# A change to a kernel

A Trainium2 kernel in raw Bass. Each change is traced through the code before it is run; then its result is given, and at the end why.

## The inputs

From the reference program:

~~~python
D_MODEL = 1024
BATCH = 1
SEQ = 512
DEPTH = 2
GRID_W = 64
CTX_LEN = 256
Q_BLOCK = 128
EPS = 1e-6
ROPE_BASE = 10000.0
H_A = 8
Q_LORA = 384
KV_LORA = 256
NOPE_A = 64
ROPE_A = 32
V_A = 64
H_B = 4
DH_B = 64
V_B = 2 * DH_B
D_FF = 2816
CONV_W = 3
QKV_B = H_B * 2 * DH_B
IN_W = Q_LORA + KV_LORA + ROPE_A + 3 * QKV_B + 2 * D_MODEL
N_EVEN = (DEPTH + 1) // 2
N_ODD = DEPTH // 2
POOL_WINDOWS = (2, 4, 8, 16)
POOL_GROUPS = 4
POOL_WIDTH = D_MODEL // 2
POOL_GDIM = POOL_WIDTH // POOL_GROUPS
SGU_GROUPS = 4
SGU_WIDTH = D_MODEL // 2
SGU_GDIM = SGU_WIDTH // SGU_GROUPS
SGU_CHUNK = 128
EVEN_IN = POOL_WIDTH + 2 * SGU_WIDTH
EVEN_MIX = POOL_WIDTH + SGU_WIDTH
NSA_HEADS = 8
NSA_KV_GROUPS = 2
NSA_HPG = NSA_HEADS // NSA_KV_GROUPS
NSA_HEAD_DIM = 64
NSA_WIDTH = NSA_HEADS * NSA_HEAD_DIM
NSA_KV_WIDTH = NSA_KV_GROUPS * NSA_HEAD_DIM
CMP_BLOCK = 32
CMP_STRIDE = 16
CMP_HIDDEN = 128
SEL_BLOCK = 64
SEL_TOPK = 16
WINDOW = 512
FORCE_SCORE = 1.0e4
ROPE_THETA = 500000.0
def setup_inputs(seed=0):
    out = dict(first_inputs(seed))
    for name, value in second_inputs(seed + 1).items():
        if name != "x":
            out[name + "_2"] = value
    return out
def setup_inputs(seed=0):
    import zlib
    import numpy as np
    out = dict(_drawn_inputs(seed))
    spreads = {}
    factors = {'g_mix': 8.0,
     'g_ffn': 3.745,
     'g_q': 8.0,
     'g_kv': 8.0,
     'lam_q1': 7.201,
     'lam_k1': 8.0,
     'lam_q2': 6.692,
     'lam_k2': 7.873,
     'g_sub': 8.0,
     'conv_b': 8.0,
     'ev_sgu_ln_b_2': 6.504,
     'od_cmp_k_pos_2': 8.0}
    for name, (base, spread) in spreads.items():
        noise = np.random.default_rng([zlib.crc32(name.encode()), seed]).standard_normal(out[name].shape)
        drawn = base * np.exp(spread * noise) if base else spread * noise
        out[name] = __import__('jax').numpy.asarray(drawn.astype(out[name].dtype))
    for name, factor in factors.items():
        out[name] = (out[name] * factor).astype(out[name].dtype)
    return out
~~~

## The kernel

This version passes the check below. Parts that the changes do not touch are left out, as marked.

~~~python
import itertools
import math
from contextlib import ExitStack
import numpy as np
from concourse import mybir
P = 128
D = 1024
DC = D // P
N_LAT, N_CTX = 512, 256
N_TOK = N_LAT + N_CTX
CTX, LAT = (0, N_CTX), (N_CTX, N_TOK)
DEPTH = 2
# ... lines 13 to 24 left out
Z_GB = Z_GA + D
# ... lines 26 to 28 left out
TT = T2 // P
# ... lines 30 to 33 left out
NSA_ROPE, NSA_THETA = NSA_D // 4, 500000.0
RET_H, RET_D, RET_THETA = 4, 128, 10000.0
O_Q = 0
O_KC, O_VC, O_KS, O_VS, O_KW, O_VW = (512 + 128 * i for i in range(6))
O_GT = 512 + 768
O_RQ = O_GT + 3 * NSA_H
# ... lines 40 to 46 stand in the diff
F32 = mybir.dt.float32
I32 = mybir.dt.int32
F32R = mybir.dt.float32r
SLOT = 2048
N_SLOTS = 2
HALF_FC = FC // 2
# ... lines 53 to 56 left out
def blocks_of(name):
    def step(start, end, width):
        return [[(a, min(a + width, end))] for a in range(start, end, width)]
    if name == "w_ada":
        return step(0, 6 * D, 256)
    if name == "w_in":
# ... lines 63 to 66 left out
        return blocks + [[(Z_GA + a, Z_GA + a + P), (Z_GB + a, Z_GB + a + P)] for a in range(0, D, P)]
# ... lines 68 to 96 left out
    nk, at, out = ROWS[name] // P, 0, []
    for _ in range(LAYERS[name]):
# ... lines 99 to 108 left out
    at, out = 0, {}
# ... lines 110 to 113 left out
C1, NV1 = columns(VEC1)
# ... lines 115 to 123 left out
        self.sem, self.name, self.step, self.count, self.at = sem, name, step, 0, {}
# ... lines 125 to 128 left out
        self.at[key] = self.count
# ... lines 130 to 133 left out
    def wait_ge(self, signal, *key):
        if signal.known is None:
            return
        self.wait_count(signal.sem, signal.name, signal.known[key] * signal.step)
# ... lines 138 to 143 left out
        self.name, self.views, self.signals = name, views, signals
# ... lines 145 to 147 left out
    def take(self, queue, *key, place=None):
        i = self.n % len(self.views) if place is None else place
        self.n += place is None
        assert key not in self.where, (self.name, key)
        if self.held[i] is not None and self.given_back is not None:
            name, event = self.given_back[self.held[i]]
            queue.wait_ge(self.signals[name], *event)
        self.held[i] = key
        self.where[key] = i
        return self.views[i]
    def at(self, *key):
        return self.views[self.known[key] if self.known else 0]
    def back(self, key, signal, *event):
        self.given[key] = signal.name, event
        return signal(*event)
    def also(self, key, signal, *event):
        self.given[key] = signal.name, event
class Turns:
    def __init__(self, items):
        self.items, self.n = items, 0
    def next(self):
        self.n += 1
        return self.items[(self.n - 1) % len(self.items)]
class Layout:
    def __init__(self, arena, start, end):
        self.arena, self.at, self.end = arena, start, end
# ... lines 174 to 202 left out
        for half in range(2):
# ... lines 204 to 209 left out
        for half in range(2):
# ... lines 211 to 229 left out
def head_items(layer, engine):
# ... lines 231 to 233 left out
    first = {i: x for x, (i, c) in enumerate(slots) if c == 0}
# ... lines 235 to 256 left out
    start, at = [], 0
# ... lines 258 to 268 left out
        lo = scored.get(2 * per_head * (n - 1) - 1, -1) + 1 if n > 1 else 0
        hi = scored[2 * per_head * n] - 1
        for i, step in enumerate(steps):
            plan[lo + i * (hi - lo) // len(steps)]["pieces"].append(step)
    gates = [[] for _ in slots]
# ... lines 274 to 296 left out
        out.extend((what, y) for at, y in ob.get(what, ()) if at == x)
# ... lines 298 to 330 left out
def build(nc, dram, out, book):
    with ExitStack() as ctx:
# ... lines 333 to 335 left out
        ws = ctx.enter_context(nc.sbuf_tensor("split_weights", [P, N_SLOTS * 2 * SLOT], F32R))
        ws = ws[:, :].rearrange("p (i s n) -> p i s n", i=N_SLOTS, s=2)
# ... lines 338 to 353 left out
            s = Signal(ctx.enter_context(nc.semaphore(name)), name, book, step)
            signals[name] = s
            return s
        def buffers(name, views):
            b = Buffers(name, views, book, signals)
            rings.append(b)
# ... lines 360 to 366 stand in the diff
            errands.append(what)
        product = signal("product")
        turned = signal("turned")
        copied = signal("copied")
        squared = signal("squared")
        logged = signal("logged")
        rooted = signal("rooted")
        h_hi = signal("h_hi")
# ... lines 375 to 381 left out
        h_lo = signal("h_lo")
        halves_sum = signal("halves_sum")
        w_lo = signal("w_lo")
        scaled = signal("scaled")
# ... lines 386 to 392 left out
        dotted = signal("ada_dotted")
        modded = signal("modded")
# ... lines 395 to 405 left out
        c_in, ident_in, wide_in, vec_in, lam_in, const_in = (
            load(n) for n in ("c", "ident", "wide", "vec", "lam", "const"))
        small_in = load("vec2")
        first_in = [load(f"first_{b}") for b in range(8)]
        x_in = {(c, s): load(f"x_{c}_{s[0]}") for s in (LAT, CTX) for c in (0, 4)}
# ... lines 411 to 419 left out
        raw = [common(SLOT) for _ in range(N_SLOTS)]
        ident, ones = common(P), common(P)
        stats = common(n_stat, 6)
        silu_c = common(DC, 2)
        eps_col, both_gain, both_eps = common(1), common(DC), common(1)
        wide_at = common.at
        wide = common(2, D)
# ... lines 427 to 429 left out
        rstd = rstd_all.rearrange("p (a b) -> p a b", a=2)
        vec2 = common(DEPTH, NV2)
        vecx = common(NV2X)
        vec = common(DEPTH, NV1)
# ... lines 434 to 436 left out
        X = lay(DC, N_TOK)
# ... lines 438 to 440 left out
        mods = [lay(6 * DC, 2) for _ in range(2)]
        gain = lay(2, DC, 2)
        lam_s = lay(DEPTH, 5)
        gsub_s = lay(DEPTH)
        region = lay.at
        assert region <= hid_at
        def h_part(k, a, b):
            return HS[:, 0, k, a:b], HS[:, 1, k, a:b]
# ... lines 449 to 453 left out
        def vc(l, name, j=0):
            return vec[:, l, C1[name][0] + j:C1[name][0] + j + 1]
        def mod(l, g, c, s):
            return mods[l][:, g * DC + c, s:s + 1]
# ... lines 458 to 481 left out
        def act_prepare():
# ... lines 483 to 488 left out
            if i >= N_SLOTS and book:
                act.wait_ge(product, *book["ended"][blocks[i - N_SLOTS]])
            act.wait_ge(raw_in[raw_slot(key)], *key)
            act.e.activation(ws[:, i % N_SLOTS, 0, 0:nk * w], raw_view(key), ACT.Copy).then_inc(*w_hi(*key))
        def dve_prepare():
# ... lines 494 to 499 left out
            i = block_no[key] % N_SLOTS
            dve.wait_ge(w_hi, *key)
            dve.e.tensor_tensor(ws[:, i, 1, 0:nk * w], raw_view(key), ws[:, i, 0, 0:nk * w].bitcast(F32),
                                ALU.subtract).then_inc(*w_lo(*key))
# ... lines 504 to 512 left out
        def mm(dst, pairs):
            n = len(pairs)
            for i, (a, b) in enumerate(pairs):
                ins = pe.e.matmul(dst, a, b, start=i == 0, stop=i == n - 1)
            return ins
        def mm3(dst, pairs, gates=()):
            n = len(pairs)
            for i, (a, b) in enumerate(pairs):
                if gates:
                    pe.wait_ge(*gates[i])
                pe.e.matmul(dst, a[0], b[0], start=i == 0, stop=False)
# ... lines 524 to 532 stand in the diff
                    a, b = pairs[k]
                    pe.e.matmul(dst, a[0], b[0], start=k == 0, stop=False)
                    pe.e.matmul(dst, a[0], b[1], start=False, stop=False)
                    last.append(pe.e.matmul(dst, a[1], b[0], start=False, stop=k == n - 1))
            return last
        ROOTS, SILU, SIGMOID, GELU = ("natural_log_exp_and_others", "silu_and_others", "sigmoid_and_others",
# ... lines 539 to 541 left out
        def act_square(site, s, c, view, **more):
            row = rows.take(act, site, s, c)[:, 0:view.shape[-1]]
            act.e.activation(row, view, ACT.Square, **more).then_inc(*squared(site, s, c))
        def pe_square(site, s, c, n, w, which):
            pe.wait_ge(squared, site, s, c)
            if c == 0:
                banks.take(pe, site, s, place=6 + which)
            ps = banks.views[6 + which]
            pe.e.matmul(ps[:, 0:w], ones, rows.at(site, s, c)[:, 0:w], start=c == 0, stop=c == n - 1).then_inc(
                *rows.back((site, s, c), product, "square", site, s, c))
        def act_square_summed(site, s, c, n, w, which, view, **more):
            if c == 0:
                act.e.activation(rstd[:, which, 0:w], view, ACT.Square, **more).then_inc(*squared(site, s, c))
            else:
                act_square(site, s, c, view, **more)
        def pool_square_summed(site, s, c, n, w, which):
            if 0 < c < n - 1:
                acc = rstd[:, which, 0:w]
# ... lines 560 to 562 left out
                pool.e.tensor_tensor(acc, acc, rows.at(site, s, c)[:, 0:w], ALU.add).then_inc(
                    *rows.back((site, s, c), pooled, site, s, c))
        def pe_square_summed(site, s, n, w, which):
            pe.wait_ge(pooled, site, s, n - 2)
            pe.wait_ge(squared, site, s, n - 1)
            ps = banks.take(pe, site, s, place=6 + which)
            pe.e.matmul(ps[:, 0:w], ones, rstd[:, which, 0:w], start=True, stop=False)
            pe.e.matmul(ps[:, 0:w], ones, rows.at(site, s, n - 1)[:, 0:w], start=False, stop=True).then_inc(
                *rows.back((site, s, n - 1), product, "square", site, s, n - 1))
        def act_log(site, s, n, w, which, width):
            act.wait_ge(product, "square", site, s, n - 1)
            act.e.activation(rstd[:, which, 0:w], banks.at(site, s)[:, 0:w], ACT.Ln, bias=eps_col,
                             scale=1.0 / width).then_inc(*banks.back((site, s), logged, site, s))
        def act_root(site, s, w, which):
            act.wait_ge(logged, site, s)
            act.e.activation(rstd[:, which, 0:w], rstd[:, which, 0:w], ACT.Exp, scale=-0.5).then_inc(*rooted(site, s))
        scratch = Layout(arena, region, arena_n)
        first_w = [scratch(SLOT) for _ in range(8)]
        junk = scratch(D)
# ... lines 582 to 584 left out
        lam_inits = [0.8 - 0.6 * math.exp(-0.3 * l) for l in range(DEPTH)]
        STREAMS = (LAT, CTX)
        def tokens_of(l):
            return slice(LAT[0] if l == DEPTH - 1 else 0, N_TOK)
        def mine(l):
            return STREAMS[:1] if l == DEPTH - 1 else STREAMS
# ... lines 591 to 660 stand in the diff
                        if before:
                            dve.wait_ge(dotted, *before)
                        before = ("first", b, j, s)
                        dve.e.tensor_tensor_reduce(
                            junk, first_w[b][:, j * D:(j + 1) * D], wide[:, s, :], 1.0, 0.0, ALU.mult, ALU.add,
                            mods[0][:, 2 * b + j, s:s + 1]).then_inc(*dotted(*before))
            dve.wait_ge(lam_in, "k")
# ... lines 668 to 687 stand in the diff
                    v = mods[l][:, g * DC:(g + 1) * DC, s]
                    a = C1["b_ada"][0] + g * DC
                    dve.e.tensor_tensor(v, v, vec[:, l, a:a + DC], ALU.add).then_inc(*modded("bias", l, g, s))
        def dve_gain(l, which, g, gname, streams):
            a = C1[gname][0]
            for s in range(streams):
                dve.wait_ge(modded, "bias", l, g, s)
                dve.e.scalar_tensor_tensor(
                    out=gain[:, which, :, s], in0=mods[l][:, g * DC:(g + 1) * DC, s], scalar=1.0,
                    in1=vec[:, l, a:a + DC], op0=ALU.add, op1=ALU.mult).then_inc(*modded("gain", l, which, s))
        mod_y = {which: buffers(f"mod_{which}", v) for which, v in
# ... lines 699 to 727 stand in the diff
        head_lay = Layout(arena, half_n0, arena_n)
        CQ = head_lay(2, Q_LORA // P, N_TOK, words=split_words)
        CKV = head_lay(2, KV_LORA // P, N_TOK, words=split_words)
        QH, KH = (head_lay(2, 2, N_TOK, words=split_words) for _ in range(2))
        wide_rows = Layout(arena, head_lay.at, arena_n)
        PR = head_lay(3, N_TOK)
        PT = [head_lay(2, 4 * P, words=split_words) for _ in range(2)]
        spare = Layout(arena, wide_at, wide_at + 2 * D)
# ... lines 736 to 739 left out
        KT = wide_rows(N_LAT)
# ... lines 741 to 751 left out
        GS = x_lay(4, N_LAT)
        kr, kr2 = slice(NOPE_A, NOPE_A + ROPE_A), slice(NOPE_A + ROPE_A, P)
        LATENTS = (("cq", CQF, CQ, ((0, 0, 2), (1, 2, 1)), "g_q"), ("ckv", CKVF, CKV, ((2, 0, 2),), "g_kv"))
        def latent_streams(l, name):
            return mine(l) if name == "cq" else STREAMS
        def pe_latents(l):
            for name, dst, _, parts, _ in LATENTS:
                n = dst.shape[1]
                squares = []
                for blk, m0, mn in parts:
                    w = pe_block("w_in", l, blk)
                    side = [(l, name, m, LAT) for m in range(mn)] if blk == 0 else []
# ... lines 764 to 772 stand in the diff
                                ps = banks.take(pe, "latent", l, name, m0 + m, s, place=turn6.next())
                                mm3(ps[:, 0:s[1] - s[0]], [(w(k, m * P, (m + 1) * P), h_part(k, *s)) for k in range(DC)],
                                    h_gates(l, 0, s)).then_inc(*product("latent", l, name, m0 + m, s))
                            if len(squares) >= len(latent_streams(l, name)):
                                pe_square(*squares.pop(0))
                            squares.append(((name, l), s, m0 + m, n, s[1] - s[0], i))
                    pe_ends(("w_in", l, blk), "latent", l, name, m0 + mn - 1, latent_streams(l, name)[-1])
                for q in squares:
                    pe_square(*q)
            w = pe_block("w_in", l, 3)
            for s in STREAMS:
                ps = banks.take(pe, "kr", l, s, place=turn6.next())
                mm3(ps[:, 0:s[1] - s[0]], [(w(k, 0, P), h_part(k, *s)) for k in range(DC)]).then_inc(*product("kr", l, s))
            pe_ends(("w_in", l, 3), "kr", l, CTX)
        def act_latents(l):
            for name, dst, split, parts, _ in LATENTS:
                n = dst.shape[1]
                for blk, m0, mn in parts:
                    act_prepare()
                    for m in range(m0, m0 + mn):
                        for s in latent_streams(l, name):
                            act.wait_ge(product, "latent", l, name, m, s)
                            act.e.activation(dst[:, m, s[0]:s[1]], banks.at("latent", l, name, m, s)[:, 0:s[1] - s[0]],
                                             ACT.Copy).then_inc(
                                *banks.back(("latent", l, name, m, s), copied, name, l, m, s))
                            act.wait_ge(copied, name, l, m, s)
                            act_square((name, l), s, m, dst[:, m, s[0]:s[1]])
                for i, s in enumerate(latent_streams(l, name)):
                    act.wait_ge(*((h_lo, l, 0, CTX, DC - 1) if name == "cq" else (normed, "cq", l, 2, mine(l)[-1])))
# ... lines 802 to 811 left out
            act.wait_ge(product, "kr", l, CTX)
            act.e.activation(KRF[kr, CTX[0]:CTX[1]], banks.at("kr", l, CTX)[kr, 0:N_CTX], ACT.Copy,
                             scale=kc("scale_a")[kr, :]).then_inc(*banks.back(("kr", l, CTX), copied, "kr", l, CTX))
            act.wait_ge(roped, l, "kr")
            act.wait_ge(copied, "kr", l, CTX)
# ... lines 817 to 820 left out
            act.wait_ge(const_in)
            act.e.activation(rot_r, kc("rot_b"), ACT.Copy).then_inc(*w_half("rot_b", l))
        a_scale = float(np.float32((NOPE_A + ROPE_A) ** -0.5))
        def dve_latents(l):
            for name, dst, split, parts, gname in LATENTS:
# ... lines 826 to 828 left out
                for i, s in enumerate(latent_streams(l, name)):
                    dve.wait_ge(rooted, (name, l), s)
# ... lines 831 to 834 left out
                for s in latent_streams(l, name):
                    for m in range(n):
                        hi, lo = (split[:, j, m, s[0]:s[1]] for j in range(2))
                        dve.wait_ge(w_half, name, l, m, s)
                        dve.e.tensor_tensor(lo, dst[:, m, s[0]:s[1]], hi.bitcast(F32), ALU.subtract).then_inc(
# ... lines 840 to 849 left out
            dve.e.tensor_tensor(KRF[kr, lat], KRF[kr, lat], KT[kr, :], ALU.add).then_inc(*roped(l, "kr"))
            for b in range(2):
                for at in (kr, kr2):
                    dve.wait_ge(w_half, "kr", l, b, kr.start)
                    dve.e.scalar_tensor_tensor(out=KH[at, b, 1, :], in0=KRF[kr, :], scalar=1.0 / a_scale,
                                               in1=KH[kr, b, 0, :].bitcast(F32), op0=ALU.mult, op1=ALU.subtract).then_inc(
# ... lines 856 to 890 left out
        def pe_gate(l, m, s, g, w, place):
            n = s[1] - s[0]
            ps = banks.take(pe, "gate", l, m, s, g, place=place)
            mm3(ps[:, 0:n], [(w(k, g * P, (g + 1) * P), h_part(k, *s)) for k in range(DC)]).then_inc(
                *product("gate", l, m, s, g))
            pe_ends(("w_in", l, 6 + H_B + m), "gate", l, m, s, g)
        def pe_heads(l):
# ... lines 898 to 907 left out
            for item in head_items(l, "pe"):
# ... lines 909 to 931 left out
                elif what == "v_b":
# ... lines 933 to 936 left out
                    mm3(ps[:, 0:256], [(h_part(k, t * P, (t + 1) * P), w_v(k, 0, 256)) for k in range(DC)]).then_inc(
                        *product("v_b", l, b, t))
                    pe_ends(("w_in", l, 4 + b), "v_b", l, b, t)
                elif what == "b_qk":
# ... lines 941 to 944 left out
                    mm3(ps[:, 0:s[1] - s[0]], [(w_qk(k, g * P, (g + 1) * P), h_part(k, *s)) for k in range(DC)]).then_inc(
# ... lines 946 to 1006 left out
                elif what == "values":
# ... lines 1008 to 1019 left out
                    for x in range(2):
                        hi, lo = (pt[:, s, 256 * x:256 * x + 256] for s in range(2))
                        first, stop, kt = c == 0 and x == 0, last and x == 1, 2 * c + x
# ... lines 1023 to 1051 left out
        def act_heads(l):
# ... lines 1053 to 1055 left out
            for item in head_items(l, "act"):
# ... lines 1057 to 1158 left out
                elif what == "ob_root":
                    n, = at
                    for s in mine(l):
                        act.wait_ge(product, "ob", l, n, s)
                        act.e.activation(SQ_B[:, n % 2, s[0]:s[1]], banks.at("ob", l, n, s)[:, 0:s[1] - s[0]], ACT.Ln,
                                         bias=eps_col, scale=1.0 / P).then_inc(*banks.back(("ob", l, n, s), logged, "ob", l, n, s))
# ... lines 1165 to 1524 left out
        def pe_ffn(l):
            for half in range(2):
                for m in range(HALF_FC):
                    w = pe_block("w_up", l, half * HALF_FC + m)
                    side = [(l, half, m, LAT, g) for g in range(2)] if (half, m) == (0, 0) else []
                    dst_of = [banks.take(pe, "up", *key, place=turn6.next()) for key in side]
# ... lines 1531 to 1642 left out
        def act_roots(site, l):
            for i, s in enumerate(mine(l)):
                act_log((site, l), s, DC, s[1] - s[0], i, D)
            for i, s in enumerate(mine(l)):
                act_root((site, l), s, s[1] - s[0], i)
# ... lines 1648 to 1678 left out
        ALL = (0, T2)
# ... lines 1680 to 1776 left out
        def pe_side(keys, w, gates, x=None):
            dst_of = [banks.take(pe, *key, place=turn6.next()) for key in keys]
# ... lines 1779 to 1782 left out
        def pe_tokens_side(key, w, width, gates):
            dst_of = [banks.take(pe, *key, tt, place=turn6.next()) for tt in range(TT)]
# ... lines 1785 to 1796 left out
        def pe_out_linear(name, site):
            gates = [(h_lo, site, ALL, k) for k in range(DC)]
# ... lines 1799 to 2187 left out
        def pe_odd_keys(site):
            gates = pre_gates(site)
# ... lines 2190 to 2465 left out
        def nsa_order(engine):
            first = {u: n for n, (u, c) in enumerate(chunk_list) if c == 0}
# ... lines 2468 to 2562 left out
        def act_nsa():
            act_tables(ROOTS)
            for what, *at in nsa_order("act"):
# ... lines 2566 to 2577 left out
                elif what == "scores":
# ... lines 2579 to 2584 left out
                    for br in range(2):
                        act.e.activation(nsa_row(i, br), banks.at("nsa_s", i, br)[:, 0:nsa_row(i, br).shape[-1]], ACT.Exp,
                                         bias=st[:, br:br + 1], accum_out=st[:, 2 + br:3 + br]).then_inc(
# ... lines 2588 to 2725 left out
        def pe_retention():
            outs = []
            for what, h in RET_ORDER:
# ... lines 2729 to 2750 left out
                elif what == "mean":
                    ps = banks.take(pe, "ret_mean", h, place=turn6.next())
                    pe.wait_ge(copied, "ret_o", h)
# ... lines 2754 to 2759 left out
                elif what == "out":
# ... lines 2761 to 2764 left out
                    pe.wait_ge(h_lo, "od_y", ALL, k)
# ... lines 2766 to 2774 left out
        def act_retention():
            act_tables(SILU)
            for what, h in RET_ORDER:
                x = h % 2
                r = rstd[:, x, :]
                if what == "g":
# ... lines 2781 to 2783 left out
                    act.e.activation(RG[:, h, :], RG[:, h, :], ACT.Silu).then_inc(*copied("ret_g", h))
# ... lines 2785 to 2793 left out
                elif what == "log":
# ... lines 2795 to 2798 left out
                    act.e.activation(r, banks.at("ret_var", h), ACT.Ln, bias=eps5, scale=1.0 / P).then_inc(
                        *banks.back(("ret_var", h), logged, "ret", h))
                elif what == "root":
                    act.wait_ge(logged, "ret", h)
                    act.e.activation(r, r, ACT.Exp, scale=-0.5).then_inc(*rooted("ret", h))
                elif what == "split":
# ... lines 2805 to 2807 left out
                    act.e.activation(h2_part(k, *ALL)[0], OY[:, k, :], ACT.Copy).then_inc(*h_hi("od_y", ALL, k))
        def dve_retention():
            dve.wait_ge(dec_in)
            for what, h in RET_ORDER:
# ... lines 2812 to 2828 left out
                elif what == "mean":
                    dve.wait_ge(product, "ret_mean", h)
                    dve.e.scalar_tensor_tensor(out=RO[x], in0=banks.at("ret_mean", h), scalar=-1.0 / P, in1=RO[x],
                                               op0=ALU.mult, op1=ALU.add).then_inc(
                        *banks.back(("ret_mean", h), conv, "ret", h))
                elif what == "root":
                    dve.wait_ge(rooted, "ret", h)
# ... lines 2836 to 2838 left out
                    dve.wait_ge(copied, "ret_g", h)
                    dve.e.tensor_tensor(OY[:, 4 + h, :], r, RG[:, h, :], ALU.mult).then_inc(*normed("ret", h))
                elif what == "split":
                    hi, lo = h2_part(h, *ALL)
                    dve.wait_ge(h_hi, "od_y", ALL, h)
                    dve.e.tensor_tensor(lo, OY[:, h, :], hi.bitcast(F32), ALU.subtract).then_inc(*h_lo("od_y", ALL, h))
# ... lines 2845 to 2851 left out
        def sp_errand(what, *rest):
            if what == "raw":
# ... lines 2854 to 2857 left out
                if n >= N_SLOTS:
                    raw_free_waits(freed[n - N_SLOTS])
                slot = slots[key] = n if n < N_SLOTS else slots[freed[n - N_SLOTS]]
                _, nk, w = block_shape(*key)
                sp.e.dma_start(raw[slot][:, 0:nk * w], flat(*key)).then_inc(*raw_in[slot](*key))
# ... lines 2863 to 2874 left out
            elif what == "store_gate":
                l, m, s, g = rest
                j = gate_no(l, m, s, g)
                sp.wait_ge(copied, "gate", l, m, s, g)
                sp.e.dma_start(g_store[EARLY.index(m), :, g, s[0]:s[1]], GS[:, j % 4, 0:s[1] - s[0]]).then_inc(
                    *gate_out[j % 4](l, j))
            elif what == "load_gate":
# ... lines 2882 to 2891 left out
                sp.e.dma_start(PG[:, x:x + 2, 0:s[1] - s[0]], g_store[EARLY.index(m), :, :, s[0]:s[1]]).then_inc(
                    *gate_in[i % 2](l, m, s))
            elif what == "store_wide":
                sp.wait_ge(activated, "wide")
                sp.e.dma_start(wide_store, wide.rearrange("p a b -> p (a b)")).then_inc(*wide_out())
            elif what == "load_wide":
# ... lines 2898 to 2900 left out
                sp.e.dma_start(wide.rearrange("p a b -> p (a b)"), wide_store).then_inc(*wide_back(l))
            elif what == "ada":
                i, (l, b, j), last = rest
                if last:
                    sp.wait_ge(dotted, *last[0:3], last[3] - 1)
# ... lines 2906 to 2909 left out
                sp.e.dma_start(ADA[i], flat("w_ada", l, b)[:, j * D:(j + 1) * D]).then_inc(*ada_in[i](l, b, j))
            elif what == "load_o":
                l, k = rest
                first = sum(p["kind"] == "A" for p in pairs_of(mine(l)))
                for i in range(2):
                    sp.wait_ge(o_out[i], l, first - 2 + (first + i) % 2)
# ... lines 2916 to 2919 left out
            elif what == "store_x":
                sp.wait_ge(conv, "down", 0, 1, DC - 1, CTX)
                sp.e.dma_start(x_store.rearrange("p (c t) -> p c t", c=DC), X[:, :, LAT[0]:LAT[1]]).then_inc(*x_out())
            elif what == "load_x":
                l, = rest
                for s in mine(l):
                    sp.wait_ge(h_lo, ("merged", l), s, DC - 1)
                for s in mine(l):
                    for c in (0, 4):
                        src = dram["x_t"].rearrange("(c p) t -> p c t", p=P)[:, c:c + 4, s[0]:s[1]] if l == 0 else \
                            x_store.rearrange("p (c t) -> p c t", c=DC)[:, c:c + 4, :]
                        sp.e.dma_start(X[:, c:c + 4, s[0]:s[1]], src).then_inc(*x_back[c, s](l))
            elif what == "even":
                sp_even()
            elif what == "positions":
                sp.wait_ge(product, "ev_w_out", DC - 1)
                sp.e.dma_start(posf.bitcast(I32), dram["positions"]).then_inc(*pos_in())
            elif what == "odd":
                sp.wait_ge(h_lo, "mix_1", DC - 1)
                for kv in range(2):
                    sp.e.dma_start(W1[kv].rearrange("p j n -> p (j n)"), flat("cmp_w1", kv, 0)).then_inc(*cmp_in[kv]())
            elif what == "cmp_w2":
                sp.wait_ge(product, "square", "mix_1", ALL, DC - 1)
                sp.e.dma_start(W2, dram["cmp_w2"].rearrange("a p n -> p a n")).then_inc(*w2_in())
            elif what == "decay":
                sp.wait_ge(product, "nsa_o", len(NSA_PAIRS) - 1)
                sp.e.dma_start(DEC, dram["decay"].rearrange("p (h t) -> p h t", h=RET_H)).then_inc(*dec_in())
# ... lines 2947 to 2952 left out
        wide_store = nc.dram_tensor("wide_store", (P, 2 * D), F32).ap()
        x_store = nc.dram_tensor("x_store", (P, DC * N_LAT), F32).ap()
        def site_of(l):
            return ("x0", 0) if l == 0 else ("x2", 0)
        def vector_program():
            dve_setup()
# ... lines 2959 to 2967 stand in the diff
                dve_out(l)
                dve_modulate(l, 1, 3, ("x1", l))
                dve_ffn(l)
                if l == 0:
                    errand("store_x")
            errand("even")
            dve_both()
            for l in range(DEPTH):
# ... lines 2976 to 2985 left out
        def tensor_program():
            pe_setup()
            for l in range(DEPTH):
                pe_latents(l)
                pe_heads(l)
                pe_merge(l)
                pe_out(l)
                pe_ffn(l)
            for l in range(DEPTH):
                (pe_even, pe_odd)[l](f"mix_{l}")
                pe_out_linear(("ev_w_out", "od_w_out")[l], ("ev_y", "od_y")[l])
# ... lines 2997 to 3005 stand in the diff
                act_out(l)
                act_modulate(l, 1, 3)
                act_ffn(l)
                if l < DEPTH - 1:
                    act_roots("x2", l)
            act_last(1)
            for l in range(DEPTH):
# ... lines 3013 to 3020 left out
        def pool_program():
            pool_setup()
            for l in range(DEPTH):
# ... lines 3024 to 3027 left out
            for l in range(DEPTH):
# ... lines 3029 to 3037 left out
        def sync_program():
# ... lines 3039 to 3041 left out
            sp.wait_ge(added, ("ffn", DEPTH - 1), DC - 1)
# ... lines 3043 to 3086 left out
        a, _ = cols[name]
# ... lines 3088 to 3110 left out
    half = NSA_ROPE // 2
# ... lines 3112 to 3193 left out
def kernel(**inputs):
# ... lines 3195 to 3198 left out
    for _ in range(2):
        nc = bacc.Bacc("TRN2", target_bir_lowering=False, num_devices=1,
                       dynamic_dma_scratch_size=64)
        dram = {n: nc.dram_tensor(n + "_dram", a.shape, mybir.dt.from_np(a.dtype), kind="ExternalInput").ap()
# ... lines 3203 to 3207 left out
~~~

## The check

Each version is built for the chip and then run in the instruction-level simulator with its race detector on. The run must end, and the outputs must be finite and agree with the reference within bounds. A version can fail by a data race, a semaphore race, a deadlock, NaN or inf, wrong values, a read of memory that it has not written, or a refusal by the build. The simulator fills memory that was never written with NaN and refuses most reads of bytes that still belong to an earlier tile.

## Change 1, to the kernel above

~~~diff
--- before.py
+++ after.py
@@ -40,7 +40,8 @@
 O_RK, O_RV, O_RG = O_RQ + 512, O_RQ + 1024, O_RQ + 1536
 assert SEL_TOPK >= T2 // SEL_BLOCK and WINDOW >= T2
 MASKED = -1.0e30
-ADA_ON_PE = (0, 2, 4)
+ADA_ON_PE = (0, 4, 5, 3, 7)
+ADA_ON_DVE = (1, 2, 6)
 ALU = mybir.AluOpType
 ACT = mybir.ActivationFunctionType
 AX = mybir.AxisListType
@@ -360,7 +361,7 @@
             return b
         pe, act, dve, pool, sp = (Queue() for _ in range(5))
         banks = buffers("bank", [psum[:, b * BANK:(b + 1) * BANK] for b in range(8)])
-        turn6 = Turns(list(range(6)))
+        turn6 = Turns([3, 4, 5, 0, 1, 2])
         gen = Turns([4, 5, 7])
         errands = []
         def errand(*what):
@@ -524,9 +525,11 @@
                 pe.e.matmul(dst, a[0], b[1], start=False, stop=False)
                 ins = pe.e.matmul(dst, a[1], b[0], start=False, stop=i == n - 1)
             return ins
-        def mm3_side(products, gates):
+        def mm3_side(products, gates, behind=None):
             n = len(gates)
             for k in range(n):
+                if behind and k:
+                    behind(k - 1)
                 pe.wait_ge(*gates[k])
                 last = []
                 for dst, pairs in products:
@@ -591,70 +594,107 @@
         def sp_setup():
             sp.e.dma_start(silu_c, dram["c_pair"].rearrange("(c p) t -> p c t", p=P)).then_inc(*c_in())
             sp.e.dma_start(ident, dram["ident"]).then_inc(*ident_in())
-            for b in range(8):
+            def ada(b):
                 at, nk, w = block_shape("w_ada", 0, b)
                 sp.e.dma_start(first_w[b], dram["w_ada"][at:at + P * nk * w].rearrange("(p n) -> p n", p=P)).then_inc(
                     *first_in[b]())
-                if b == 0:
-                    sp.e.dma_start(wide, dram["c_wide"]).then_inc(*wide_in())
-                if b == 5:
-                    x_src = dram["x_t"].rearrange("(c p) t -> p c t", p=P)
-                    for s in STREAMS:
-                        for c in (0, 4):
-                            sp.e.dma_start(X[:, c:c + 4, s[0]:s[1]], x_src[:, c:c + 4, s[0]:s[1]]).then_inc(
-                                *x_in[c, s]())
+            def x(s):
+                for c in (0, 4):
+                    sp.e.dma_start(X[:, c:c + 4, s[0]:s[1]], dram["x_t"].rearrange("(c p) t -> p c t", p=P)[
+                        :, c:c + 4, s[0]:s[1]]).then_inc(*x_in[c, s]())
+            ada(0)
+            sp.e.dma_start(wide, dram["c_wide"]).then_inc(*wide_in())
+            for b in (1, 4, 2, 5, 6):
+                ada(b)
+            x(LAT)
             sp.e.dma_start(vec, dram["vec1"].rearrange("l p n -> p l n")).then_inc(*vec_in())
             sp.e.dma_start(lam_q, dram["lam"][:, 0].rearrange("l p a n -> p l a n")).then_inc(*lam_in("q"))
             sp.e.dma_start(lam_k, dram["lam"][:, 1].rearrange("l p a n -> p l a n")).then_inc(*lam_in("k"))
+            sp_errand("raw")
+            ada(3)
+            ada(7)
+            x(CTX)
             sp.e.dma_start(const, dram["const1"]).then_inc(*const_in())
+            sp.e.dma_start(vecx, dram["vec2x"]).then_inc(*small_in("vecx"))
+            sp_errand("raw")
             sp.e.dma_start(vec2, dram["vec2"].rearrange("l p n -> p l n")).then_inc(*small_in("vec2"))
-            sp.e.dma_start(vecx, dram["vec2x"]).then_inc(*small_in("vecx"))
         def pool_setup():
             pool.e.memset(ones, 1.0).then_inc(*filled("ones"))
             pool.e.memset(eps_col, EPS).then_inc(*filled("eps"))
+        def ada_row(b):
+            return first_w[b][0:2, 0:2 * P]
+        def pe_ada(b):
+            w = first_w[b].rearrange("p (k n) -> p k n", k=DC)
+            ps = banks.take(pe, "ada", b, place=ADA_ON_PE.index(b) % 3)
+            pe.wait_ge(first_in[b])
+            mm(ps[0:2, 0:2 * P], [(silu_c[:, k, :], w[:, k, :]) for k in range(DC)]).then_inc(*product("ada", b))
+        def pe_ada_turn(b):
+            ps = banks.views[ADA_ON_PE.index(b) % 3]
+            pe.wait_ge(copied, "ada_row", b)
+            for j in range(2):
+                ins = pe.e.transpose(ps[:, 2 * (P + j):2 * (P + j) + 2], ada_row(b)[:, j * P:(j + 1) * P], ident[0:2, 0:2])
+            ins.then_inc(*turned("ada", b))
+        def act_ada(b):
+            act.wait_ge(product, "ada", b)
+            act.e.activation(ada_row(b), banks.at("ada", b)[0:2, 0:2 * P], ACT.Copy).then_inc(*copied("ada_row", b))
+            act.wait_ge(turned, "ada", b)
+            act.e.activation(mods[0][:, 2 * b:2 * b + 2, :],
+                             banks.at("ada", b)[:, 2 * P:2 * P + 4].rearrange("p (a b) -> p a b", b=2), ACT.Copy).then_inc(
+                *banks.back(("ada", b), copied, "ada", b))
         def pe_setup():
             pe.wait_ge(activated, "silu_c")
             pe.wait_ge(filled, "ones")
             pe.wait_ge(ident_in)
-            for b in ADA_ON_PE:
-                w = first_w[b].rearrange("p (k n) -> p k n", k=DC)
-                ps = banks.take(pe, "ada", b, place=turn6.next())
-                pe.wait_ge(first_in[b])
-                for j in range(2):
-                    ins = mm(ps[:, 2 * j:2 * j + 2],
-                             [(w[:, k, j * P:(j + 1) * P], silu_c[:, k, :]) for k in range(DC)])
-                ins.then_inc(*product("ada", b))
-            for i, s in enumerate(STREAMS):
-                for c in range(DC):
-                    pe_square(("x0", 0), s, c, DC, s[1] - s[0], i)
+            for b in ADA_ON_PE[0:3]:
+                pe_ada(b)
+                pe_ada_turn(b)
+            for c in range(DC):
+                pe_square(("x0", 0), LAT, c, DC, N_LAT, 0)
+            pe_ada(3)
+            pe_ada_turn(3)
+            pe_ada(7)
+        def pe_behind_first(k):
+            if k == 0:
+                pe_ada_turn(7)
+            else:
+                pe_square(("x0", 0), CTX, k - 1, DC, N_CTX, 1)
         def act_setup():
             act.wait_ge(c_in)
             act.e.activation(silu_c, silu_c, ACT.Silu).then_inc(*activated("silu_c"))
             act.wait_ge(wide_in)
             act.e.activation(wide, wide, ACT.Silu).then_inc(*activated("wide"))
             act_tables(ROOTS)
-            for b in ADA_ON_PE:
-                act.wait_ge(product, "ada", b)
-                act.e.activation(mods[0][:, 2 * b:2 * b + 2, :],
-                                 banks.at("ada", b)[:, 0:4].rearrange("p (a b) -> p a b", b=2), ACT.Copy).then_inc(
-                    *banks.back(("ada", b), copied, "ada", b))
+            for b in ADA_ON_PE[0:3]:
+                act_ada(b)
             act.wait_ge(filled, "eps")
-            for i, s in enumerate(STREAMS):
-                for c in range(DC):
-                    act.wait_ge(x_in[c // 4 * 4, s])
-                    act_square(("x0", 0), s, c, X[:, c, s[0]:s[1]])
+            for c in range(DC):
+                act.wait_ge(x_in[c // 4 * 4, LAT])
+                act_square(("x0", 0), LAT, c, X[:, c, LAT[0]:LAT[1]])
             act.wait_ge(dotted, "lam")
             act.e.activation(lam_s[:, :, 2:4], lam_s[:, :, 0:2], ACT.Exp).then_inc(*exped("lam"))
             act_prepare()
+            act_log(("x0", 0), LAT, DC, N_LAT, 0, D)
+            act_root(("x0", 0), LAT, N_LAT, 0)
+        def act_first_modulate():
+            for c in range(DC):
+                act_high(0, 0, 0, 0, LAT, c)
+                if c == 0:
+                    act_ada(3)
+                elif c == 2:
+                    act_ada(7)
+                if c:
+                    act.wait_ge(x_in[(c - 1) // 4 * 4, CTX])
+                    act_square(("x0", 0), CTX, c - 1, X[:, c - 1, CTX[0]:CTX[1]])
+            act_square(("x0", 0), CTX, DC - 1, X[:, DC - 1, CTX[0]:CTX[1]])
+            act_log(("x0", 0), CTX, DC, N_CTX, 1, D)
+            act_root(("x0", 0), CTX, N_CTX, 1)
+            for c in range(DC):
+                act_high(0, 0, 0, 1, CTX, c)
         def dve_setup():
-            for _ in range(N_SLOTS):
-                errand("raw")
             dve.wait_ge(activated, "wide")
             errand("store_wide")
             before = None
-            for b in range(8):
-                if b in ADA_ON_PE:
-                    continue
+            for b in ADA_ON_DVE:
                 dve.wait_ge(first_in[b])
                 for j in range(2):
                     for s in range(2):
@@ -668,20 +708,49 @@
             dve.e.tensor_tensor(lam_p, lam_q, lam_k, ALU.mult).then_inc(*modded("lam_p"))
             dve.wait_ge(modded, "lam_p")
             dve.e.tensor_reduce(lam_s[:, :, 0:2], lam_p, AX.X, ALU.add).then_inc(*dotted("lam"))
+            dve.wait_ge(vec_in)
+            for l in range(DEPTH):
+                dve.e.tensor_scalar(gsub_s[:, l:l + 1], vc(l, "g_sub"), (1.0 - lam_inits[l]), None, ALU.mult).then_inc(
+                    *modded("g_sub", l))
+            dve.wait_ge(copied, "ada", 5)
+            dve_first_gain(0, 0)
+            dve_first_gain(0, 1)
             dve.wait_ge(exped, "lam")
             for l in range(DEPTH):
                 dve.e.scalar_tensor_tensor(
                     out=lam_s[:, l, 4:5], in0=lam_s[:, l, 3:4], scalar=-lam_inits[l], in1=lam_s[:, l, 2:3],
                     op0=ALU.add, op1=ALU.subtract).then_inc(*modded("lam", l))
-            dve.wait_ge(vec_in)
-            for l in range(DEPTH):
-                dve.e.tensor_scalar(gsub_s[:, l:l + 1], vc(l, "g_sub"), (1.0 - lam_inits[l]), None, ALU.mult).then_inc(
-                    *modded("g_sub", l))
-            dve.wait_ge(copied, "ada", ADA_ON_PE[-1])
-            dve.wait_ge(small_in, "vecx")
-            dve.wait_ge(const_in)
-            dve.wait_ge(dotted, *before)
             dve_prepare()
+        def dve_first_gain(half, s):
+            at = half * DC // 2
+            for g in range(2):
+                v = mods[0][:, g * DC + at:g * DC + at + DC // 2, s]
+                a = C1["b_ada"][0] + g * DC + at
+                dve.e.tensor_tensor(v, v, vec[:, 0, a:a + DC // 2], ALU.add).then_inc(*modded("bias", 0, g, half, s))
+            dve.wait_ge(modded, "bias", 0, 1, half, s)
+            a = C1["g_mix"][0] + at
+            dve.e.scalar_tensor_tensor(
+                out=gain[:, 0, at:at + DC // 2, s], in0=v, scalar=1.0, in1=vec[:, 0, a:a + DC // 2],
+                op0=ALU.add, op1=ALU.mult).then_inc(*modded("gain", 0, 0, half, s))
+        def dve_first_modulate():
+            for i, s in enumerate(STREAMS):
+                n = s[1] - s[0]
+                if i:
+                    dve.wait_ge(const_in)
+                    dve.wait_ge(small_in, "vecx")
+                dve.wait_ge(rooted, ("x0", 0), s)
+                dve.wait_ge(modded, "gain", 0, 0, i, i)
+                for c in range(DC + 1):
+                    if i == 0 and c == DC // 2:
+                        dve.wait_ge(copied, "ada", 7)
+                        dve.wait_ge(dotted, "first", 6, 1, 1)
+                        dve_first_gain(1, 0)
+                        dve_first_gain(1, 1)
+                        dve.wait_ge(modded, "gain", 0, 0, 1, 1)
+                    if c < DC:
+                        dve_scale(0, 0, i, s, c)
+                    if c:
+                        dve_low(0, 0, 0, i, s, c - 1)
         def dve_mods(l, groups, streams):
             for g in groups:
                 for s in range(streams):
@@ -699,29 +768,35 @@
                  ((0, mod_rows), (1, [arena[:, ffn_rows_at + i * T2:ffn_rows_at + (i + 1) * T2] for i in range(2)]))}
         def dve_modulate(l, which, shift_group, site):
             for i, s in enumerate(STREAMS if which == 0 else mine(l)):
-                n = s[1] - s[0]
                 dve.wait_ge(rooted, site, s)
                 dve.wait_ge(modded, "gain", l, which, i)
                 for c in range(DC + 1):
                     if c < DC:
-                        y = mod_y[which].take(dve, l, s, c)[:, 0:n]
-                        dve.e.scalar_tensor_tensor(
-                            out=y, in0=X[:, c, s[0]:s[1]], scalar=gain[:, which, c, i:i + 1], in1=rstd[:, i, 0:n],
-                            op0=ALU.mult, op1=ALU.mult).then_inc(*scaled(l, which, s, c))
+                        dve_scale(l, which, i, s, c)
                     if c:
-                        hi, lo = h_part(c - 1, *s)
-                        y = mod_y[which].at(l, s, c - 1)[:, 0:n]
-                        dve.wait_ge(h_hi, l, which, s, c - 1)
-                        dve.e.scalar_tensor_tensor(
-                            out=lo, in0=y, scalar=mod(l, shift_group, c - 1, i), in1=hi.bitcast(F32), op0=ALU.add,
-                            op1=ALU.subtract).then_inc(*mod_y[which].back((l, s, c - 1), h_lo, l, which, s, c - 1))
+                        dve_low(l, which, shift_group, i, s, c - 1)
+        def dve_scale(l, which, i, s, c):
+            n = s[1] - s[0]
+            y = mod_y[which].take(dve, l, s, c)[:, 0:n]
+            dve.e.scalar_tensor_tensor(
+                out=y, in0=X[:, c, s[0]:s[1]], scalar=gain[:, which, c, i:i + 1], in1=rstd[:, i, 0:n],
+                op0=ALU.mult, op1=ALU.mult).then_inc(*scaled(l, which, s, c))
+        def dve_low(l, which, shift_group, i, s, c):
+            hi, lo = h_part(c, *s)
+            y = mod_y[which].at(l, s, c)[:, 0:s[1] - s[0]]
+            dve.wait_ge(h_hi, l, which, s, c)
+            dve.e.scalar_tensor_tensor(
+                out=lo, in0=y, scalar=mod(l, shift_group, c, i), in1=hi.bitcast(F32), op0=ALU.add,
+                op1=ALU.subtract).then_inc(*mod_y[which].back((l, s, c), h_lo, l, which, s, c))
         def act_modulate(l, which, shift_group):
             for i, s in enumerate(STREAMS if which == 0 else mine(l)):
                 for c in range(DC):
-                    hi, _ = h_part(c, *s)
-                    act.wait_ge(scaled, l, which, s, c)
-                    act.e.activation(hi, mod_y[which].at(l, s, c)[:, 0:s[1] - s[0]], ACT.Identity,
-                                     bias=mod(l, shift_group, c, i)).then_inc(*h_hi(l, which, s, c))
+                    act_high(l, which, shift_group, i, s, c)
+        def act_high(l, which, shift_group, i, s, c):
+            hi, _ = h_part(c, *s)
+            act.wait_ge(scaled, l, which, s, c)
+            act.e.activation(hi, mod_y[which].at(l, s, c)[:, 0:s[1] - s[0]], ACT.Identity,
+                             bias=mod(l, shift_group, c, i)).then_inc(*h_hi(l, which, s, c))
         def h_gates(l, which, s):
             return [(h_lo, l, which, s, c) for c in range(DC)]
         half_n0 = arena_n // 2
@@ -764,9 +839,12 @@
                     dst_of = [banks.take(pe, "latent", *key, place=turn6.next()) for key in side]
                     if side:
                         last = mm3_side([(ps, [(w(k, m * P, (m + 1) * P), h_part(k, *LAT)) for k in range(DC)])
-                                         for m, ps in enumerate(dst_of)], h_gates(l, 0, LAT))
+                                         for m, ps in enumerate(dst_of)], h_gates(l, 0, LAT), None if l else pe_behind_first)
                         for key, ins in zip(side, last):
                             ins.then_inc(*product("latent", *key))
+                        if l == 0:
+                            for c in (DC - 2, DC - 1):
+                                pe_square(("x0", 0), CTX, c, DC, N_CTX, 1)
                     for m in range(mn):
                         for i, s in enumerate(latent_streams(l, name)):
                             if (l, name, m0 + m, s) not in side:
@@ -2959,9 +3037,11 @@
             for l in range(DEPTH):
                 if l:
                     dve.wait_ge(dotted, l, 7, 1, 1)
-                dve_mods(l, [0, 1], 2)
-                dve_gain(l, 0, 1, "g_mix", 2)
-                dve_modulate(l, 0, 0, site_of(l))
+                    dve_mods(l, [0, 1], 2)
+                    dve_gain(l, 0, 1, "g_mix", 2)
+                    dve_modulate(l, 0, 0, site_of(l))
+                else:
+                    dve_first_modulate()
                 dve_latents(l)
                 dve_heads(l)
                 dve_merge(l)
@@ -2997,9 +3077,11 @@
                 pe_glu(l, f"ffn_{l}")
         def scalar_program():
             act_setup()
-            act_roots("x0", 0)
             for l in range(DEPTH):
-                act_modulate(l, 0, 0)
+                if l:
+                    act_modulate(l, 0, 0)
+                else:
+                    act_first_modulate()
                 act_latents(l)
                 act_heads(l)
                 act_merge(l)
~~~

### Trace

1. Hunks in order.
 - Constants: `ADA_ON_PE` becomes (0, 4, 5, 3, 7); `ADA_ON_DVE` is (1, 2, 6).
 - `turn6` now starts at bank 3.
 - `mm3_side` gains the hook `behind`.
 - Setup functions: SP's DMA order changes (vecx before vec2, two raw loads moved inside). PE uses `silu_c` as stationary operand, then transposes a row kept in `first_w[b]`. ACT splits LAT and CTX work. DVE loses its closing waits and gains `dve_first_gain` and `dve_first_modulate`.
 - `dve_scale`, `dve_low` and `act_high` are factored out.
 - `pe_latents` passes `pe_behind_first` for layer 0.
 - Vector and scalar programs branch on `l`.

2. Coverage of the first mods. Block b is 256 columns, so it fills chunks 2b and 2b+1 of `mods[0]`. PE covers 0, 3, 4, 5, 7 and DVE covers 1, 2, 6: all eight, once each. Half 0 of `dve_first_gain` reads group 0 chunks 0–3 (blocks 0, 1) and group 1 chunks 8–11 (blocks 4, 5). `dve.wait_ge(copied, "ada", 5)` covers 0, 4, 5 because ACT copies in that order. Block 1 is behind the `dotted` chain: each dot product waits for its predecessor, and block 6 comes after. Half 1 needs 2, 3, 6, 7, met by `copied, "ada", 7` and `dotted, "first", 6, 1, 1`. The coverage closes.

3. Shapes of the new PE work. `mm` contracts 128 partitions: stationary [128, 2], moving [128, 256], output [2, 256], which is 1 KiB of one bank. ACT copies it to `first_w[b][0:2, 0:256]` after `product, "ada", b`, so the matmuls have finished reading that buffer. The transpose takes [2, 128] with a 2×2 identity and writes [128, 2] at columns 256 + 2j. ACT reads columns 256–259 as (chunk, stream), which matches `mods[0][:, 2*b:2*b+2, :]`. The transpose clears written bits in the bank, but the first group is complete and already copied (`pe.wait_ge(copied, "ada_row", b)`), so neither value nor collision suffers.

4. Banks. Places are 0, 1, 2, 0, 1 for blocks 0, 4, 5, 3, 7. Taking bank 0 for block 3 waits on `copied, "ada", 0`; bank 1 for block 7 waits on `copied, "ada", 4`. The two side latents take banks 3 and 4, CTX m = 0 takes 5, and the following one takes 0, gated by the give-back of `("ada", 3)`. Squares are in 6 and 7. No overlap is found.

5. Can PE and ACT lock up in the interleaving? ACT at c = 0 writes high 0, then runs `act_ada(3)`; PE has issued `pe_ada(3)` and waits in `pe_ada_turn(3)` for that row. At c = 2 ACT runs `act_ada(7)` and waits for `turned`. PE reaches `pe_ada_turn(7)` at k = 1, before gate h_lo 1, after gate h_lo 0. DVE gives low 0 after scale 1, with high 0 already done. DVE stops at c = 4 for `copied, "ada", 7`; by then it has issued scale 3 and low 2, so ACT had scale 2 available. In a middle trip, k = 4, PE consumes CTX square 2, which ACT issued at its c = 3. At k = 7 it consumes square 5, and 6 and 7 follow the loop. No cycle appears.

6. Bias and gain ordering. For LAT, DVE waits for `"gain", 0, 0, 0, 0`; for c ≥ 4 it also waits for `"gain", 0, 0, 1, 1`. For CTX, `modded, "gain", 0, 0, i, i` with i = 1 names the last gain written. ACT's bias read follows `scaled`, which DVE raises after those waits. Ordered.

7. X and raw. ACT waits for `x_in[0, CTX]` before square 0 and `x_in[4, CTX]` before square 4; DVE's read of X for CTX follows `rooted`. The two raw loads have n = 0 and 1, below `N_SLOTS`, so they wait for nothing and have one semaphore per slot. How `sp_errand("raw")` picks its key is left out.

8. Lifetime of `first_w[3]` and `first_w[7]`. They now remain in use during LAT modulation, in scratch from `region`. The places of `mod_rows` and `HS` are left out (`assert region <= hid_at` alone shows little), so overlap can be neither shown nor excluded. This stays open and carries no weight.

9. Now the reordered small loads. `small_in = load("vec2")` is one signal, whereas `x_in` and `first_in` are tables of signals. `Signal` keeps one `count` and one `sem`, and stores `self.at[key] = self.count`. A wait is for `signal.known[key] * signal.step`. Before, vec2 had key count 1 and vecx count 2, so a wait on "vecx" was for 2 × 16 = 32: both transfers complete, no ambiguity. After the change the order is:
 `sp.e.dma_start(vecx, ...).then_inc(*small_in("vecx"))`
 `sp_errand("raw")`
 `sp.e.dma_start(vec2, ...).then_inc(*small_in("vec2"))`
 Now "vecx" has count 1 and its wait is for 16.

10. Does anything hold back vec2 until that wait has passed? SP waits for nothing between: the raw load is n = 1 and skips `raw_free_waits`. DVE's `dve.wait_ge(small_in, "vecx")` comes at i = 1 of `dve_first_modulate`, after all LAT chunks, and no instruction on SP waits for DVE before vec2. So both DMAs may be in flight on one semaphore while a wait for 16 is pending. The Trainium skill's page on DMA says that a semaphore counts independently finishing engines, that completion is not FIFO per issuing queue, and that two DMAs sharing a semaphore can let an earlier threshold pass early. Sixteen can thus be made of some increments of vecx and some of vec2: a wait that different increments can meet.

11. Could the same objection hit `lam_in`? There "q" is first, "k" second, and the only printed wait is on "k", for 32, both together. That use is sound, and shows what the old `small_in` order did. `wait_ge(small_in, "vecx")` formerly also guaranteed vec2; now it does not. Later readers of vec2 and any wait of their own are left out, so a data race on vec2 is possible but not shown.

12. Removed waits elsewhere. `const_in` moved to the start of CTX. `dotted, *before` became the explicit key (6, 1, 1), which is the last of (1, 2, 6) × 2 × 2. `g_sub` still follows `vec_in`, as does the gain. These close.

13. Weighing. Bank reuse, the transposes and the interleaving hold. The fault met in the printed lines is the threshold of 16 on `small_in` while vec2's sixteen increments can also arrive; it depends on issue order and the lack of any SP wait, both printed. A vec2 data race would come later. The forecast is a semaphore race on `small_in`.

Verdict before the run: it fails with a semaphore race (chance of passing: 12 in 100).

### Result

The version failed with a semaphore race.

~~~text
SemaphoreRace: DVE (I-145) waits for semaphore $142 vec2_loaded >= 16, which can be met by SP (I-29704) (incremented it to 16) and also by SP (I-29706) (incremented it to 32): on hardware the wait may pass after either.
~~~

## Trying a fix

Steps 9 and 10 found it: DVE (I-145) is the "vecx" wait for 16, SP (I-29704) the vecx load, SP (I-29706) the vec2 load. The repair must make "vecx" count 32 again; reordering also restores any left-out wait on that key.

~~~diff
--- before.py
+++ after.py
@@ -616,7 +616,7 @@
             x(CTX)
             sp.e.dma_start(const, dram["const1"]).then_inc(*const_in())
-            sp.e.dma_start(vecx, dram["vec2x"]).then_inc(*small_in("vecx"))
             sp_errand("raw")
             sp.e.dma_start(vec2, dram["vec2"].rearrange("l p n -> p l n")).then_inc(*small_in("vec2"))
+            sp.e.dma_start(vecx, dram["vec2x"]).then_inc(*small_in("vecx"))
         def pool_setup():
             pool.e.memset(ones, 1.0).then_inc(*filled("ones"))
~~~

With vec2 first, "vecx" has count 2 and the DVE wait is for 32, which needs every increment of both loads; DVE readers of vec2 are covered again. No count total or space changes, and the second raw load stays early. The remaining risk is a fault hidden until now: scratch held by first_w[3] and first_w[7] during LAT modulation, or a left-out reader that relied on the earlier setup waits. Passing is the likelier outcome. Chance of passing: 77 in 100.

The patched version passed the check.

The run confirms that the race is gone and that no fault hid behind it in the simulator; the patched version was not run on a chip. The patch cures the fault: the "vecx" wait is for 32 again. It gives up one part of the change, vecx ahead of vec2. That "vecx" must ask for 32 again was too strict. Naming "vec2" in the printed DVE wait, or giving vecx its own signal, would keep that order. Neither was run. The first also needs every left-out wait on "vecx" to be changed, and the second needs the readers of vec2 to be ordered after its load. Left-out waits on "vecx" were a guess.

## Why change 1 failed

An increment that a `wait_ge` does not count, but that could help meet it in place of those it counts, must be ordered after the wait, or after the increments that the wait counts. The increments of vec2 were ordered after neither, and the message reports that the wait for 16 can be met by either load. The Trainium skill's page on DMA gives the hardware reason, which step 10 cites. Before the change, vec2 then vecx made the wait ask for the sum of both DMAs, which no partial mix reaches. On a chip the failing order could let DVE's wait for 16 pass before vecx has landed (not run).

The trace in hindsight. The forecast was right, and steps 9 and 10 decided it. Step 11's contrast with `lam_in` holds. The doubt in step 8, scratch overlap of `first_w[3]` and `first_w[7]`, rested on left-out lines; the patched version leaves those uses unchanged and passed, which settles it for the simulator only. Step 11's possible data race on vec2 is not shown by any run of the failing version; in the patched version the wait on "vecx" covers both loads again. Step 7 left the key choice of `sp_errand("raw")` open, and the patched version keeps both calls.

To carry over. When DMAs that share one counting semaphore are reordered, recompute each wait's threshold: a wait for 16 on the first is unsafe unless the second's increments are ordered after that wait or after the first's increments.
